# MoE row buffers in DRAM: the up-front clearing of x_rows and y_rows and its semaphore waits

A Trainium2 kernel in raw Bass, reviewed for correctness before it was run.

## The reference

~~~python
import jax, jax.numpy as jnp
from jax import lax
import numpy as np
D_MODEL = 1024
BATCH = 1
SEQ = 256
DEPTH = 1
DEC_BATCH = 1
DEC_SEQ = 64
PAST_LEN = 512
CHUNK = 64
N_META = 16
Q_BLOCK = 128
M_HEADS = 4
M_DK = D_MODEL // M_HEADS
M_DV = D_MODEL // M_HEADS
M_QK = M_HEADS * M_DK
M_V = M_HEADS * M_DV
CONV_W = 4
A_HEADS = 8
NOPE_DIM = 128
ROPE_DIM = 64
V_HEAD = 128
Q_LORA = 3 * D_MODEL // 8
KV_LORA = D_MODEL // 4
ROPE_THETA = 10000.0
ATTN_SCALE = (NOPE_DIM + ROPE_DIM) ** -0.5
N_EXPERTS = 32
TOP_K = 4
D_FF = D_MODEL
SWIGLU_LIMIT = 7.0
SWIGLU_ALPHA = 1.702
MOE_BLOCK = 128
EPS = 1e-6
IN_SIZES = (2 * M_QK, M_V, M_V, M_HEADS, M_HEADS, Q_LORA, KV_LORA, ROPE_DIM, D_MODEL, D_MODEL)
IN_SPLITS = tuple(int(s) for s in np.cumsum(IN_SIZES)[:-1])
D_IN = int(sum(IN_SIZES))
kernel_name = 'hybrid_mlstm_mla_moe_stream_step'
def rmsnorm(x, g):
    xf = x.astype(jnp.float32)
    y = xf * lax.rsqrt(jnp.mean(xf * xf, axis=-1, keepdims=True) + EPS)
    return (y * g.astype(jnp.float32)).astype(x.dtype)
def rope(x, pos):
    half = x.shape[-1] // 2
    freqs = ROPE_THETA ** (-jnp.arange(half, dtype=jnp.float32) / half)
    ang = pos.astype(jnp.float32)[:, None] * freqs[None, :]
    shape = (ang.shape[0],) + (1,) * (x.ndim - 3) + (half,)
    cos = jnp.cos(ang).reshape(shape)
    sin = jnp.sin(ang).reshape(shape)
    xf = x.astype(jnp.float32)
    x1, x2 = xf[..., :half], xf[..., half:]
    return jnp.concatenate([x1 * cos - x2 * sin, x1 * sin + x2 * cos], axis=-1).astype(x.dtype)
def causal_conv(u, buf, w, b):
    xp = jnp.concatenate([buf.astype(u.dtype), u], axis=1)
    t = u.shape[1]
    out = b
    for j in range(CONV_W):
        out = out + xp[:, j:j + t] * w[j]
    return out, xp[:, xp.shape[1] - (CONV_W - 1):]
def mlstm_chunk(C, n, m, q, k, v, ig, lf):
    L = q.shape[1]
    b = jnp.swapaxes(jnp.cumsum(lf, axis=1), 1, 2)
    it = jnp.swapaxes(ig, 1, 2)
    causal = jnp.tril(jnp.ones((L, L), dtype=bool))
    d = jnp.where(causal, b[..., :, None] - b[..., None, :] + it[..., None, :], -jnp.inf)
    inter = b + m[..., None]
    m_t = jnp.maximum(inter, jnp.max(d, axis=-1))
    w_intra = jnp.exp(d - m_t[..., None])
    w_inter = jnp.exp(inter - m_t)
    s = jnp.einsum('blhd,bshd->bhls', q, k) * w_intra
    num = (jnp.einsum('bhls,bshe->blhe', s, v)
           + jnp.swapaxes(w_inter, 1, 2)[..., None] * jnp.einsum('blhd,bhde->blhe', q, C))
    qn = jnp.sum(s, axis=-1) + w_inter * jnp.einsum('blhd,bhd->bhl', q, n)
    den = jnp.maximum(jnp.abs(qn), jnp.exp(-m_t))
    h = num / jnp.swapaxes(den, 1, 2)[..., None]
    m_new = m_t[..., -1]
    w_prev = jnp.exp(b[..., -1] + m - m_new)
    w_k = jnp.exp(b[..., -1:] - b + it - m_new[..., None])
    C_new = w_prev[..., None, None] * C + jnp.einsum('bhs,bshd,bshe->bhde', w_k, k, v)
    n_new = w_prev[..., None] * n + jnp.einsum('bhs,bshd->bhd', w_k, k)
    return h, C_new, n_new, m_new
def mlstm_scan(C, n, m, q, k, v, ig, lf):
    B, T = q.shape[0], q.shape[1]
    nc = T // CHUNK
    def to_chunks(a):
        return jnp.moveaxis(a.reshape((B, nc, CHUNK) + a.shape[2:]), 1, 0)
    def step(carry, xs):
        h, C1, n1, m1 = mlstm_chunk(carry[0], carry[1], carry[2], *xs)
        return (C1, n1, m1), h
    (C, n, m), hs = lax.scan(step, (C, n, m), tuple(to_chunks(a) for a in (q, k, v, ig, lf)))
    h = jnp.moveaxis(hs, 0, 1).reshape((B, T) + hs.shape[3:])
    return h, C, n, m
def mla_attend(q_lat, q_rope, lat, kr, mask):
    s = (jnp.einsum('bqhr,bkr->bhqk', q_lat, lat)
         + jnp.einsum('bqhp,bkp->bhqk', q_rope, kr)).astype(jnp.float32) * ATTN_SCALE
    s = jnp.where(mask, s, -jnp.inf)
    p = jax.nn.softmax(s, axis=-1).astype(lat.dtype)
    return jnp.einsum('bhqk,bkr->bqhr', p, lat)
def moe(x2, w_router, b_router, w_gu, b_gu, w_dn, b_dn):
    M = x2.shape[0]
    logits = (x2 @ w_router).astype(jnp.float32) + b_router.astype(jnp.float32)
    top_v, top_i = lax.top_k(logits, TOP_K)
    gates = jax.nn.softmax(top_v, axis=-1)
    A = M * TOP_K
    flat_e = top_i.reshape(A)
    order = jnp.argsort(flat_e)
    se = flat_e[order]
    stok = order // TOP_K
    sgate = gates.reshape(A)[order]
    counts = jnp.zeros((N_EXPERTS,), jnp.int32).at[flat_e].add(1)
    pcounts = (counts + MOE_BLOCK - 1) // MOE_BLOCK * MOE_BLOCK
    start = jnp.cumsum(counts) - counts
    pend = jnp.cumsum(pcounts)
    pstart = pend - pcounts
    dest = pstart[se] + jnp.arange(A, dtype=jnp.int32) - start[se]
    n_blk = -(-A // MOE_BLOCK) + N_EXPERTS
    xs = jnp.zeros((n_blk * MOE_BLOCK, x2.shape[1]), x2.dtype).at[dest].set(x2[stok])
    blk_e = jnp.minimum(jnp.searchsorted(pend, jnp.arange(n_blk, dtype=jnp.int32) * MOE_BLOCK, side='right'),
                        N_EXPERTS - 1)
    def expert_block(args):
        xb, e = args
        gu = xb @ w_gu[e] + b_gu[e]
        gate = jnp.minimum(gu[:, :D_FF], SWIGLU_LIMIT)
        up = jnp.clip(gu[:, D_FF:], -SWIGLU_LIMIT, SWIGLU_LIMIT)
        hid = (up + 1.0) * gate * jax.nn.sigmoid(SWIGLU_ALPHA * gate)
        return hid @ w_dn[e] + b_dn[e]
    ys = lax.map(expert_block, (xs.reshape(n_blk, MOE_BLOCK, x2.shape[1]), blk_e))
    ys = ys.reshape(n_blk * MOE_BLOCK, x2.shape[1])
    return jnp.zeros_like(x2).at[stok].add(ys[dest] * sgate[:, None].astype(x2.dtype))
def trunk_layer(x, rope_pos, conv_buf, C0, n0, m0, lat_past, kr_past, prompt, lw):
    (g_mix, w_in, b_if, w_conv, b_conv, g_mh, w_proj_a, g_q, g_kv, w_uq, w_uk, w_uv, w_proj_b,
     w_out, g_ffn, w_router, b_router, w_gu, b_gu, w_dn, b_dn) = lw
    B, T, _ = x.shape
    z = rmsnorm(x, g_mix) @ w_in
    qk_pre, v_m, o_m, i_pre, f_pre, c_q, c_kv, k_r, g_a, g_b = jnp.split(z, IN_SPLITS, axis=-1)
    qk, new_buf = causal_conv(qk_pre, conv_buf, w_conv, b_conv)
    qk = jax.nn.silu(qk).astype(jnp.float32)
    q_m = qk[..., :M_QK].reshape(B, T, M_HEADS, M_DK)
    k_m = qk[..., M_QK:].reshape(B, T, M_HEADS, M_DK) * (M_DK ** -0.5)
    v_h = v_m.astype(jnp.float32).reshape(B, T, M_HEADS, M_DV)
    ig = i_pre.astype(jnp.float32) + b_if[:M_HEADS].astype(jnp.float32)
    lf = jax.nn.log_sigmoid(f_pre.astype(jnp.float32) + b_if[M_HEADS:].astype(jnp.float32))
    C0 = C0.astype(jnp.float32)
    n0 = n0.astype(jnp.float32)
    m0 = m0.astype(jnp.float32)
    if prompt:
        h0, C, n, m = mlstm_chunk(C0, n0, m0, q_m[:, :N_META], k_m[:, :N_META], v_h[:, :N_META],
                                  ig[:, :N_META], lf[:, :N_META])
        h1, C, n, m = mlstm_scan(C, n, m, q_m[:, N_META:], k_m[:, N_META:], v_h[:, N_META:],
                                 ig[:, N_META:], lf[:, N_META:])
        hm = jnp.concatenate([h0, h1], axis=1)
    else:
        hm, C, n, m = mlstm_chunk(C0, n0, m0, q_m, k_m, v_h, ig, lf)
    hm = hm * lax.rsqrt(jnp.mean(hm * hm, axis=-1, keepdims=True) + EPS)
    hm = (hm * g_mh.astype(jnp.float32).reshape(M_HEADS, M_DV)).reshape(B, T, M_V).astype(x.dtype)
    y_a = (hm * jax.nn.sigmoid(o_m)) @ w_proj_a
    q = (rmsnorm(c_q, g_q) @ w_uq).reshape(B, T, A_HEADS, NOPE_DIM + ROPE_DIM)
    q_nope = q[..., :NOPE_DIM]
    q_rope = rope(q[..., NOPE_DIM:], rope_pos)
    q_lat = jnp.einsum('bthn,rhn->bthr', q_nope, w_uk)
    lat = rmsnorm(c_kv, g_kv)
    kr = rope(k_r, rope_pos)
    if prompt:
        p = jnp.arange(T)
        kc = jnp.where(p < N_META, -1, (p - N_META) // CHUNK)
        o_meta = mla_attend(q_lat[:, :N_META], q_rope[:, :N_META], lat, kr,
                            jnp.broadcast_to(kc[None, :] < 0, (N_META, T)))
        nb = (T - N_META) // Q_BLOCK
        def blocks(a):
            return jnp.swapaxes(a[:, N_META:].reshape((B, nb, Q_BLOCK) + a.shape[2:]), 0, 1)
        def attend_block(args):
            ql, qr, bi = args
            qc = (bi * Q_BLOCK + jnp.arange(Q_BLOCK)) // CHUNK
            return mla_attend(ql, qr, lat, kr, kc[None, :] <= qc[:, None])
        o_fr = lax.map(attend_block, (blocks(q_lat), blocks(q_rope), jnp.arange(nb)))
        o_fr = jnp.swapaxes(o_fr, 0, 1).reshape(B, T - N_META, A_HEADS, KV_LORA)
        o_lat = jnp.concatenate([o_meta, o_fr], axis=1)
    else:
        keys_lat = jnp.concatenate([lat_past.astype(lat.dtype), lat], axis=1)
        keys_kr = jnp.concatenate([kr_past.astype(kr.dtype), kr], axis=1)
        o_lat = mla_attend(q_lat, q_rope, keys_lat, keys_kr, jnp.ones((T, keys_lat.shape[1]), dtype=bool))
    o_v = jnp.einsum('bthr,rhv->bthv', o_lat, w_uv).reshape(B, T, A_HEADS * V_HEAD)
    y_b = o_v @ w_proj_b
    mixed = jax.nn.sigmoid(g_a) * y_a + jax.nn.sigmoid(g_b) * y_b
    x = x + mixed @ w_out
    f = moe(rmsnorm(x, g_ffn).reshape(B * T, D_MODEL), w_router, b_router, w_gu, b_gu, w_dn, b_dn)
    x = x + f.reshape(B, T, D_MODEL)
    return x, (lat, kr, C, n, m, new_buf)
def setup_inputs(seed: int = 0) -> dict:
    key = jax.random.key(seed)
    ks = iter(jax.random.split(key, 40))
    def nrm(shape, scale):
        return jax.random.normal(next(ks), shape, jnp.float32) * scale
    def gain(shape):
        return 1.0 + nrm(shape, 0.01)
    b_if = jnp.concatenate([nrm((DEPTH, M_HEADS), 0.1),
                            jnp.linspace(3.0, 6.0, M_HEADS)[None, :] + nrm((DEPTH, M_HEADS), 0.1)], axis=-1)
    return {
        'x_prompt': nrm((BATCH, SEQ, D_MODEL), 1.0),
        'x_sample': nrm((DEC_BATCH, DEC_SEQ, D_MODEL), 1.0),
        'cache_kv_latent': nrm((DEPTH, DEC_BATCH, PAST_LEN, KV_LORA), 1.0),
        'cache_k_rope': nrm((DEPTH, DEC_BATCH, PAST_LEN, ROPE_DIM), 1.0),
        'state_mlstm_C': nrm((DEPTH, DEC_BATCH, M_HEADS, M_DK, M_DV), 0.02),
        'state_mlstm_n': nrm((DEPTH, DEC_BATCH, M_HEADS, M_DK), 0.1),
        'state_mlstm_m': nrm((DEPTH, DEC_BATCH, M_HEADS), 1.0),
        'state_conv': nrm((DEPTH, DEC_BATCH, CONV_W - 1, 2 * M_QK), 1.0),
        'meta_tokens': nrm((N_META, D_MODEL), 1.0),
        'g_mix_norm': gain((DEPTH, D_MODEL)),
        'w_in': nrm((DEPTH, D_MODEL, D_IN), D_MODEL ** -0.5),
        'b_if': b_if,
        'w_conv': nrm((DEPTH, CONV_W, 2 * M_QK), CONV_W ** -0.5),
        'b_conv': nrm((DEPTH, 2 * M_QK), 0.01),
        'g_mh_norm': gain((DEPTH, M_V)),
        'w_proj_a': nrm((DEPTH, M_V, D_MODEL), M_V ** -0.5),
        'g_q_norm': gain((DEPTH, Q_LORA)),
        'g_kv_norm': gain((DEPTH, KV_LORA)),
        'w_uq': nrm((DEPTH, Q_LORA, A_HEADS * (NOPE_DIM + ROPE_DIM)), Q_LORA ** -0.5),
        'w_uk': nrm((DEPTH, KV_LORA, A_HEADS, NOPE_DIM), KV_LORA ** -0.5),
        'w_uv': nrm((DEPTH, KV_LORA, A_HEADS, V_HEAD), KV_LORA ** -0.5),
        'w_proj_b': nrm((DEPTH, A_HEADS * V_HEAD, D_MODEL), (A_HEADS * V_HEAD) ** -0.5),
        'w_out': nrm((DEPTH, D_MODEL, D_MODEL), D_MODEL ** -0.5),
        'g_ffn_norm': gain((DEPTH, D_MODEL)),
        'w_router': nrm((DEPTH, D_MODEL, N_EXPERTS), D_MODEL ** -0.5),
        'b_router': nrm((DEPTH, N_EXPERTS), 0.01),
        'w_gate_up': nrm((DEPTH, N_EXPERTS, D_MODEL, 2 * D_FF), D_MODEL ** -0.5),
        'b_gate_up': nrm((DEPTH, N_EXPERTS, 2 * D_FF), 0.01),
        'w_down': nrm((DEPTH, N_EXPERTS, D_FF, D_MODEL), D_FF ** -0.5),
        'b_down': nrm((DEPTH, N_EXPERTS, D_MODEL), 0.01),
        'g_final_norm': gain((D_MODEL,)),
    }
def reference(x_prompt, x_sample, cache_kv_latent, cache_k_rope, state_mlstm_C, state_mlstm_n, state_mlstm_m,
              state_conv, meta_tokens, g_mix_norm, w_in, b_if, w_conv, b_conv, g_mh_norm, w_proj_a, g_q_norm,
              g_kv_norm, w_uq, w_uk, w_uv, w_proj_b, w_out, g_ffn_norm, w_router, b_router, w_gate_up, b_gate_up,
              w_down, b_down, g_final_norm):
    B, S = x_prompt.shape[0], x_prompt.shape[1]
    DB, DS = x_sample.shape[0], x_sample.shape[1]
    PL = cache_kv_latent.shape[2]
    xp = jnp.concatenate([jnp.broadcast_to(meta_tokens.astype(x_prompt.dtype)[None], (B, N_META, D_MODEL)),
                          x_prompt], axis=1)
    pos_p = jnp.arange(N_META + S)
    pos_s = N_META + PL + jnp.arange(DS)
    xs = x_sample
    p_states = []
    s_states = []
    for l in range(DEPTH):
        lw = (g_mix_norm[l], w_in[l], b_if[l], w_conv[l], b_conv[l], g_mh_norm[l], w_proj_a[l], g_q_norm[l],
              g_kv_norm[l], w_uq[l], w_uk[l], w_uv[l], w_proj_b[l], w_out[l], g_ffn_norm[l], w_router[l],
              b_router[l], w_gate_up[l], b_gate_up[l], w_down[l], b_down[l])
        xp, ps = trunk_layer(xp, pos_p, jnp.zeros((B, CONV_W - 1, 2 * M_QK), xp.dtype),
                             jnp.zeros((B, M_HEADS, M_DK, M_DV), jnp.float32),
                             jnp.zeros((B, M_HEADS, M_DK), jnp.float32),
                             jnp.zeros((B, M_HEADS), jnp.float32), None, None, True, lw)
        xs, ss = trunk_layer(xs, pos_s, state_conv[l], state_mlstm_C[l], state_mlstm_n[l], state_mlstm_m[l],
                             cache_kv_latent[l], cache_k_rope[l], False, lw)
        p_states.append(ps)
        s_states.append(ss)
    p_lat = jnp.stack([st[0] for st in p_states])
    p_kr = jnp.stack([st[1] for st in p_states])
    p_C = jnp.stack([st[2] for st in p_states])
    p_n = jnp.stack([st[3] for st in p_states])
    p_m = jnp.stack([st[4] for st in p_states])
    p_conv = jnp.stack([st[5] for st in p_states])
    s_lat = jnp.stack([st[0] for st in s_states])
    s_kr = jnp.stack([st[1] for st in s_states])
    s_C = jnp.stack([st[2] for st in s_states])
    s_n = jnp.stack([st[3] for st in s_states])
    s_m = jnp.stack([st[4] for st in s_states])
    s_conv = jnp.stack([st[5] for st in s_states])
    y_prompt = rmsnorm(xp[:, N_META:], g_final_norm)
    y_sample = rmsnorm(xs, g_final_norm)
    return (y_prompt, y_sample, p_lat, p_kr, p_C, p_n, p_m, p_conv, s_lat, s_kr, s_C, s_n, s_m, s_conv)
_drawn_inputs = setup_inputs
def setup_inputs(seed=0):
    import zlib
    import numpy as np
    out = dict(_drawn_inputs(seed))
    spreads = {}
    factors = {'state_mlstm_m': 3.537,
     'b_conv': 2.704,
     'g_mh_norm': 23.921,
     'g_q_norm': 6.674,
     'g_kv_norm': 4.318,
     'b_gate_up': 24.776,
     'b_down': 86.053,
     'g_final_norm': 194.046,
     'cache_kv_latent': 8.0,
     'cache_k_rope': 8.0,
     'g_ffn_norm': 4.466,
     'b_router': 12.244}
    for name, (base, spread) in spreads.items():
        noise = np.random.default_rng([zlib.crc32(name.encode()), seed]).standard_normal(out[name].shape)
        drawn = base * np.exp(spread * noise) if base else spread * noise
        out[name] = __import__('jax').numpy.asarray(drawn.astype(out[name].dtype))
    for name, factor in factors.items():
        out[name] = (out[name] * factor).astype(out[name].dtype)
    return out
~~~

## The kernel before

This version passed the check below.

Parts that the change does not touch are left out, as marked.

~~~python
import concourse.bass as bass
import numpy as np
from concourse import mybir
from contextlib import ExitStack
F32 = mybir.dt.float32
I32 = mybir.dt.int32
U32 = mybir.dt.uint32
ALU = mybir.AluOpType
ACT = mybir.ActivationFunctionType
AX = mybir.AxisListType
D = 1024
KD = D // 128
TS, TM, TX = 64, 16, 256
TP = TM + TX
NT = TS + TP
PAST = 512
ROWS = [(0, 128), (128, 128), (256, NT - 256)]
CHUNKS = [(0, 64), (64, 16)] + [(80 + 64 * c, 64) for c in range(4)]
KEYS = [(64, 128), (192, 128), (320, 16), (0, 64)]
MH, AH = 4, 8
NOPE, ROPE, KVL, QL = 128, 64, 256, 384
NE, TOPK, BLK = 32, 4, 64
MAXB = NE + NT * TOPK // BLK
NB1 = MAXB + 2
SCALE = float(np.float32((NOPE + ROPE) ** -0.5))
EPS = 1e-6
LIMIT, ALPHA = 7.0, 1.702
NEG = -1e30
CONST_AT = {}
# ... lines 30 to 34 left out
CONST_N = _at
def constants():
# ... lines 37 to 58 left out
    put("expert", np.tile(np.arange(NE), (128, 1)))
    put("block", np.tile(np.arange(NB1), (128, 1)))
    put("lane", np.arange(128)[:, None] - 32 * np.arange(4)[None, :])
    return c
PANELS = (["ifq", "kv"] + [f"qk{i}" for i in range(4)] + ["v0", "v1", "o0", "o1", "uq0", "uq1", "ukuv"]
          + [f"g{i}" for i in range(4)] + ["pa0", "pa1", "pb0", "pb1", "wo0", "wo1"])
SLOT = 4096
UPSLOT, DNSLOT = [4, 5, 3, 0], [1, 2]
# ... lines 67 to 115 left out
JOBS = job_list()
JOB = {name: n for n, name in enumerate(JOBS)}
# ... lines 118 to 120 left out
def build(nc, i, o, x_rows_dram, y_rows_dram):
    with ExitStack() as ctx:
        def sb(name, shape, dt=F32):
            return ctx.enter_context(nc.sbuf_tensor(name, shape, dt))
        def sem(name):
            return ctx.enter_context(nc.semaphore(name))
# ... lines 127 to 176 left out
        R_IG, R_LF, R_B, R_A, R_MX, R_WI, R_DN, R_WK = (rows4[:, n, :] for n in range(8))
# ... lines 178 to 184 left out
        C = r3(r_c[:, 0:2056], 8)
# ... lines 186 to 232 left out
        firsti = small(NE)
        pick = r3(small(4 * BLK), 4)
        xg = r3(r_kv[:, 0:512], 8)
        hidT = r3(r_kv[:, 512:1024], 4)
# ... lines 237 to 240 left out
        hid = r_v[:, 0:512]
        xrow = r_v[0:BLK, 1216:2240]
        yrow = r_xt[:, 1280:1792]
        def up_w(c):
# ... lines 245 to 248 left out
        NVEC = 109
        banks = [ctx.enter_context(nc.psum_tensor(f"bank{b}", [128, 512], F32)) for b in range(8)]
# ... lines 251 to 279 left out
        desti_set, blocks_out, x_sent = sem("desti_set"), sem("blocks_out"), sem("x_sent")
        yrow_free, zero_set, rows_zeroed = sem("yrow_free"), sem("zero_set"), sem("rows_zeroed")
        fin_y = [sem(f"fin_y{t}") for t in range(3)]
        dve_step, act_step = sem("dve_step"), sem("act_step")
# ... lines 284 to 334 left out
        def _(sp):
# ... lines 336 to 360 left out
            sp.dma_start(C[:, :, 0:256], i["state_mlstm_C"][0, 0].rearrange("h (b p) e -> p (h b) e", p=128)
                         ).then_inc(ld_mem, 16)
            sp.dma_start(b_router_b[:, :], i["b_router"].broadcast_to([128, NE])).then_inc(ld_mem, 16)
            for p in range(4, len(PANELS)):
                filled(sp, *last_job[PANELS[p - 4]])
# ... lines 366 to 382 left out
            filled(sp, "yb", 7)
            sp.dma_start(g_ffn_b, i["g_ffn_norm"].broadcast_to([128, D])).then_inc(ld_late, 16)
            sp.dma_start(up_w(2), gu[:, 0, 4:6, :]).then_inc(chunk_in[2], 16)
            sp.dma_start(up_w(3), gu[:, 0, 6:8, :]).then_inc(chunk_in[3], 16)
# ... lines 387 to 390 left out
            sp.dma_start(w_rt, i["w_router"][0].rearrange("(k p) e -> p k e", p=128)).then_inc(ld_late, 16)
            sp.dma_start(g_fin_b, i["g_final_norm"].rearrange("(a d) -> a d", a=1).broadcast_to([128, D])
                         ).then_inc(ld_late, 16)
            sp.dma_start(dn_w(0), dn[:, 0, 0:4, :]).then_inc(chunk_in[4], 16)
            sp.dma_start(dn_w(1), dn[:, 0, 4:8, :]).then_inc(chunk_in[5], 16)
            sp.wait_ge(moe_tab, 1)
            with sp.Fori(1, NE) as e:
                before = sp.value_load(firsti[0:1, bass.ds(e, 1)].bitcast(I32), min_val=0, max_val=MAXB)
                for c in range(4):
                    sp.wait_ge(m_up, before * 4 + c + 1)
# ... lines 401 to 407 left out
        def _(pe):
# ... lines 409 to 685 left out
            def tokens_turned():
                for k in range(8):
                    ins = turn(xt_bank[:, BLK * k:BLK * k + BLK], xrow[:, 128 * k:128 * k + 128])
                ins.then_inc(m_gath, 1)
            pe.wait_ge(moe_tab, 1)
            taken(pe, "cnt")
            for t in range(3):
                taken(pe, "pos", t)
                for s in range(2):
                    taken(pe, "bd", t, s)
            nb = pe.value_load(nbi[0:1, 0:1].bitcast(I32), min_val=NE, max_val=MAXB)
            pe.wait_ge(m_xrow, 16)
            tokens_turned()
            with pe.Fori(0, nb) as b:
                e = pe.value_load(bei[0:1, bass.ds(b, 1)].bitcast(I32), min_val=0, max_val=NE - 1)
                def half(bank, t):
                    return bank[BLK * t:BLK * t + BLK, :]
                pe.wait_ge(m_pick, b + 1)
                for q in range(4):
# ... lines 705 to 733 left out
                for c in range(2):
                    pe.wait_ge(chunk_in[4 + c], 16 * e + 16)
                    w = dn_w(c)
                    for j in range(4):
                        for t in range(2):
                            ins = pe.matmul(half(out_bank, t), hidT[:, j, BLK * c:BLK * c + BLK],
                                            w[:, j, 512 * t:512 * t + 512], start=(c == 0 and j == 0),
                                            stop=(c == 1 and j == 3), skip_group_check=True)
                    ins.then_inc(m_down, 1)
        @block.scalar
        def _(act):
# ... lines 745 to 750 left out
                n = JOB[name]
                ins.then_inc(bank_free[n % 8], 1)
                act.wait_ge(bank_free[n % 8], n // 8 + 1)
            def signal(ins, s, v):
                ins.then_inc(s, 1)
                act.wait_ge(s, v)
            def copy(out, src, scale=1.0):
                return act.activation(out, src, ACT.Copy, scale=scale)
            act.wait_ge(ld_x, 80)
            for t, (_, n) in enumerate(ROWS):
                signal(act.activation(xn_rows[0:n, t, :], x_rows[0:n, t, :], ACT.Square, accum_out=ss[0:n, t:t + 1]),
                       rms_s, t + 1)
            for t, (_, n) in enumerate(ROWS):
                act.wait_ge(rms_v, t + 1)
                signal(act.activation(ss[0:n, t:t + 1], ss[0:n, t:t + 1], ACT.Sqrt), rms_s, 4 + t)
            filled(act, "vecT")
            take(copy(vec[:, 0:NVEC], bank(("vecT",))[:, 0:NVEC]), "vecT")
            filled(act, "convT")
            take(copy(convst[:, :, :], bank(("convT",))[:, 0:48].rearrange("p (j c) -> p j c", j=3)), "convT")
            for n in range(3):
                filled(act, "cq", n)
                signal(act.activation(sq[:, n, :], bank(("cq", n))[:, 0:NT], ACT.Square), cq_ready, n + 1)
                take(copy(cq[:, n, :], bank(("cq", n))[:, 0:NT], vec[:, V_GQ + n:V_GQ + n + 1]), "cq", n)
            for n in range(2):
                filled(act, "ckv", n)
                signal(act.activation(sq[:, 3 + n, :], bank(("ckv", n))[:, 0:NT], ACT.Square), cq_ready, n + 4)
                take(copy(lat[:, n, :], bank(("ckv", n))[:, 0:NT]), "ckv", n)
            filled(act, "kr")
            take(copy(kr_raw, bank(("kr",))[0:64, 0:NT]), "kr")
            for n, r in enumerate((rq, rk)):
                act.wait_ge(low_v, n + 1)
                signal(act.activation(r, r, ACT.Sqrt), low_s, n + 1)
            act.wait_ge(lg_d, 1)
            signal(act.activation(R_MX, R_A, ACT.Exp), lg_a, 1)
            act.wait_ge(lg_d, 2)
            signal(act.activation(R_MX, R_MX, ACT.Ln), lg_a, 2)
            act.wait_ge(gates_x, 1)
            step(act.activation(R_WI, R_WI, ACT.Exp, scale=-1.0))
            step(act.activation(R_DN, R_DN, ACT.Exp, scale=-1.0))
            signal(act.activation(R_WK, R_WK, ACT.Exp), gates4, 1)
            def sigmoid_qk(n):
                act.wait_ge(conv_done, n + 1)
                if n >= 2:
                    act.wait_ge(qk_ready, n - 1)
                signal(act.activation(sig[:, n % 2, :], qk[:, n, :], ACT.Sigmoid), sig_ready, n + 1)
            act.wait_ge(pad_set, 1)
            for n in range(16):
                if n == 8:
                    for t, (c0, m) in enumerate(KEYS):
                        filled(act, "kvrow", t)
                        take(copy(kvrow[0:m, t, :], bank(("kvrow", t))[0:m, 0:320]), "kvrow", t)
                filled(act, "qk", n)
                if n >= 2:
                    act.wait_ge(conv_done, n - 1)
                    act.wait_ge(tail_done, n - 1)
                p = bank(("qk", n))
                step(copy(u_pad[:, n % 2, 0:3], convst[:, :, n]))
                step(copy(u_pad[:, n % 2, 3:67], p[:, 0:64]))
                take(copy(u_pad[:, n % 2, 70:342], p[:, 64:NT]), "qk", n)
                if n:
                    sigmoid_qk(n - 1)
            sigmoid_qk(15)
            for h in range(4):
                filled(act, "wi", h)
                take(copy(wib[:, h, :], bank(("wi", h))[:, 0:NT]), "wi", h)
                step(copy(wprev[:, h, 0:1], wib[:, h, 63:64]))
                signal(copy(wprev[:, h, 1:6], wib[:, h, 79:NT:64]), wprev_ready, h + 1)
            for n in range(8):
                filled(act, "v", n)
                take(copy(vT[:, n, :], bank(("v", n))[:, 0:NT]), "v", n)
            filled(act, "convrow")
            take(copy(tailrow[:, :], bank(("convrow",))[0:96, 0:128]), "convrow")
            for n in range(8):
                filled(act, "o", n)
                take(act.activation(oT[:, n, :], bank(("o", n))[:, 0:NT], ACT.Sigmoid), "o", n)
            for h in range(4):
                taken(act, "mx", h)
            taken(act, "cols")
            for c, (c0, m) in enumerate(CHUNKS):
                if c:
                    taken(act, "s", c - 1)
                for h in range(4):
                    signal(act.activation(wexp[0:m, h, 0:m], emat[0:m, h, c0:c0 + m], ACT.Exp,
                                          bias=colT[0:m, c, 0, h:h + 1]), e_ready, 4 * c + h + 1)
                if c >= 2:
                    filled(act, "upd", c - 2, 7)
                for s in range(2):
                    filled(act, "krow", c, s)
                    p = bank(("krow", c, s))
                    h = 2 * s
                    step(copy(krow[0:m, c % 2, 256 * h:256 * h + 256], p[0:m, 0:256], colT[0:m, c, 2, h:h + 1]))
                    take(copy(krow[0:m, c % 2, 256 * h + 256:256 * h + 512], p[0:m, 256:512],
                              colT[0:m, c, 2, h + 1:h + 2]), "krow", c, s)
                for s in range(2):
                    filled(act, "vrow", c, s)
                    v = vrow[0:m, c % 2, :].rearrange("p (h e) -> p h e", h=4)[:, 2 * s:2 * s + 2, 0:256]
                    take(copy(v, bank(("vrow", c, s))[0:m, :].rearrange("p (h e) -> p h e", h=2)), "vrow", c, s)
                if c >= 2:
                    filled(act, "hT", c - 2)
                elif c == 1:
                    act.wait_ge(rows_zeroed, 16 * 17)
                for h in range(4):
                    filled(act, "num", c, h)
                    p = bank(("num", c, h))
                    step(act.activation(junk[0:m, 0:256], p[0:m, 0:256], ACT.Square, accum_out=hs[0:m, 0, h:h + 1]))
                    take(copy(num[0:m, c % 2, h, :], p[0:m, 0:257]), "num", c, h)
                act.wait_ge(hs_v, c + 1)
                signal(act.activation(hs[0:m, 4, :], hs[0:m, 3, :], ACT.Sqrt), hs_s, c + 1)
                if c in (0, 5):
                    filled(act, "nT", c)
                    take(copy(nrow[:, c // 5, :], bank(("nT", c))[0:8, 0:128]), "nT", c)
            for t in range(4):
                filled(act, "cacheT", t)
                p = bank(("cacheT", t))
                step(copy(cache_lat[:, :, 128 * t:128 * t + 128], p[:, 0:256].rearrange("p (r t) -> p r t", r=2)))
                take(copy(cache_kr[:, 128 * t:128 * t + 128], p[0:64, 256:384]), "cacheT", t)
            for hp in range(4):
                filled(act, "ukT", hp)
                take(copy(ukT[:, :, :], bank(("ukT", hp))[:, :].rearrange("p (h r) -> p h r", h=2)), "ukT", hp)
                for n in range(4):
                    filled(act, "ql", hp, n)
                    for j, (dst, src) in enumerate(by_chunk(qlat[:, n % 2, :], n // 2, bank(("ql", hp, n))[:, 0:NT])):
                        if j < 2:
                            step(copy(dst, src))
                        else:
                            take(copy(dst, src), "ql", hp, n)
                for c in range(7):
                    if c < 6:
                        u, m = 6 * hp + c, CHUNKS[c][1]
                        act.wait_ge(pmax, u + 1)
                        if u >= 2:
                            filled(act, "pT", (u - 2) // 6, (u - 2) % 6, 1 if (u - 2) % 6 == 0 else 0)
                        parts = [(0, PAST), (PAST, TS)] if c == 0 else [(0, CHUNKS[c][0] + m - TS)]
                        for p, (at, n) in enumerate(parts):
                            take(act.activation(prob[0:2 * m, u % 2, at:at + n], bank(("sc", hp, c, p))[0:2 * m, 0:n],
                                                ACT.Exp, bias=st[0:2 * m, u % 2, 3:4], scale=SCALE,
                                                accum_out=st[0:2 * m, u % 2, 4 + p:5 + p]), "sc", hp, c, p)
                    if c:
                        u, (c0, m) = 6 * hp + c - 1, CHUNKS[c - 1]
                        n = c0 + m - TS
                        if u >= 2:
                            filled(act, "ol", (u - 2) // 6, (u - 2) % 6)
                        filled(act, "pT", hp, c - 1, 0)
                        p = bank(("pT", hp, c - 1, 0))[:, :].rearrange("p (k q) -> p k q", k=4)
                        if c == 1:
                            take(copy(pT[:, u % 2, 0:4, :], p), "pT", hp, 0, 0)
                            filled(act, "pT", hp, 0, 1)
                            take(copy(pT[0:64, u % 2, 4, :], bank(("pT", hp, 0, 1))[0:64, 0:128]), "pT", hp, 0, 1)
                        else:
                            f, rest = n // 128, n % 128
                            if f:
                                step(copy(pT[:, u % 2, 0:f, 0:2 * m], p[:, 0:f, 0:2 * m]))
                            take(copy(pT[0:rest, u % 2, f, 0:2 * m], p[0:rest, f, 0:2 * m]), "pT", hp, c - 1, 0)
                for h in (0, 1):
                    filled(act, "ov", hp, h)
                    take(copy(ovT[:, 2 * hp + h, :], bank(("ov", hp, h))[:, 0:NT]), "ov", hp, h)
            for n in range(16):
                filled(act, "g", n)
                take(act.activation(gates[:, n, :], bank(("g", n))[:, 0:NT], ACT.Sigmoid), "g", n)
            for t, (_, n) in enumerate(ROWS):
                taken(act, "out", t, 0)
                taken(act, "out", t, 1)
                signal(act.activation(x2[0:n, t, :], x1[0:n, t, :], ACT.Square, accum_out=ss[0:n, 8 + t:9 + t]),
                       x1_ss, t + 1)
                act.wait_ge(x1_v, t + 1)
                signal(act.activation(ss[0:n, 8 + t:9 + t], ss[0:n, 8 + t:9 + t], ACT.Sqrt), x1_s, t + 1)
            for t, (c0, m) in enumerate(ROWS):
                for s in range(2):
                    filled(act, "x2T", t, s)
                    take(copy(x2T[:, 4 * s:4 * s + 4, c0:c0 + m],
                              bank(("x2T", t, s))[:, 0:4 * m].rearrange("p (k t) -> p k t", k=4)), "x2T", t, s)
            for t, (_, n) in enumerate(ROWS):
                act.wait_ge(gate_x, t + 1)
                signal(act.activation(gate[0:n, t, 0:4], gate[0:n, t, 0:4], ACT.Exp, accum_out=gsum[0:n, t:t + 1]),
                       gate_e, t + 1)
            act.wait_ge(moe_tab, 1)
            nb = act.value_load(nbi[0:1, 0:1].bitcast(I32), min_val=NE, max_val=MAXB)
            def tokens():
                return copy(xg[:, :, :], banks[0][:, :].rearrange("p (k s) -> p k s", k=8))
            act.wait_ge(m_gath, 1)
            signal(tokens(), m_xg, 1)
            with act.Fori(0, nb) as b:
                act.wait_ge(m_gt, b + 1)
                act.activation(sg, gt, ACT.Sigmoid, scale=ALPHA).then_inc(m_sig, 1)
                act.wait_ge(m_gath, b + 2)
                tokens().then_inc(m_xg, 1)
                act.wait_ge(m_turn, b + 1)
                copy(hidT[:, :, :], banks[1][:, :].rearrange("p (j s) -> p j s", j=4)).then_inc(m_hidT, 1)
                act.wait_ge(m_down, 2 * b + 2)
                act.wait_ge(yrow_free, b + 1)
                copy(yrow, banks[4][:, :]).then_inc(m_yrow, 1)
                act.wait_ge(m_yrow, b + 1)
                act.wait_ge(moe_tab, 1)
                act.nop()
            for t, (_, n) in enumerate(ROWS):
                act.wait_ge(fin_v, 2 * t + 1)
                signal(act.activation(x2[0:n, t, :], x1[0:n, t, :], ACT.Square, accum_out=ss[0:n, 12 + t:13 + t]),
                       fin_ss, t + 1)
                act.wait_ge(fin_v, 2 * t + 2)
                signal(act.activation(ss[0:n, 12 + t:13 + t], ss[0:n, 12 + t:13 + t], ACT.Sqrt), fin_s, t + 1)
        @block.vector
        def _(dve):
# ... lines 953 to 979 left out
            for t, (c0, m) in enumerate(ROWS):
                for s in range(2):
                    filled(dve, "xT", t, s)
                    g = vec[:, V_GMIX + 4 * s:V_GMIX + 4 * s + 4].unsqueeze(2).broadcast_to([128, 4, m])
                    take(tt(xT[:, 4 * s:4 * s + 4, c0:c0 + m],
                            bank(("xT", t, s))[:, 0:4 * m].rearrange("p (k t) -> p k t", k=4), g, ALU.mult),
# ... lines 986 to 1063 left out
            for c, (c0, m) in enumerate(CHUNKS):
# ... lines 1065 to 1071 left out
                for h in range(4):
                    q = qk[:, 2 * h:2 * h + 2, q0:q0 + m]
                    ins = tt(q, q, wib[:, h:h + 1, c0:c0 + m].broadcast_to([128, 2, m]), ALU.mult)
                    if h < 3:
                        step(ins)
# ... lines 1077 to 1185 left out
                step(dve.max_index(topi[0:m, t, :].bitcast(U32), top[0:m, t, :], logit[0:m, t, :]))
                step(dve.tensor_copy(topif[0:m, t, :], topi[0:m, t, :].bitcast(U32)))
                for k in range(4):
                    step(ts(onehot[0:m, t, k, :], cst("expert")[0:m, :], topif[0:m, t, k:k + 1], ALU.is_equal))
                c = chosen[0:m, t, :]
                step(tt(c, onehot[0:m, t, 0, :], onehot[0:m, t, 1, :], ALU.add))
                step(tt(c, c, onehot[0:m, t, 2, :], ALU.add))
                signal(tt(c, c, onehot[0:m, t, 3, :], ALU.add), chosen_set, t + 1)
                signal(ts(gate[0:m, t, 0:4], top[0:m, t, 0:4], top[0:m, t, 0:1], ALU.subtract), gate_x, t + 1)
            for t, (_, m) in enumerate(ROWS):
                filled(dve, "pos", t)
                take(dve.tensor_copy(posm[0:m, t, :], bank(("pos", t))[0:m, 0:NE]), "pos", t)
            filled(dve, "cnt")
            cnt = bank(("cnt",))[:, 0:NE]
            step(ts(nblk, cnt, float(BLK), ALU.is_gt, 1.0, ALU.add))
            more = range(2 * BLK, NT, BLK)
            for n in more:
                ins = stt(nblk, cnt, float(n), nblk, ALU.is_gt, ALU.add)
                if n == more[-1]:
                    take(ins, "cnt")
                else:
                    step(ins)
            step(dve.tensor_tensor_scan(pend, cst("ones")[:, 0:NE], nblk, 0.0, ALU.mult, ALU.add))
            step(tt(start, pend, nblk, ALU.subtract))
            for t, (_, m) in enumerate(ROWS):
                step(stt(posm[0:m, t, :], start[0:m, :], float(BLK), posm[0:m, t, :], ALU.mult, ALU.add))
                for k in range(4):
                    step(dve.tensor_tensor_reduce(t32[0:m, :], onehot[0:m, t, k, :], posm[0:m, t, :], 1.0, 0.0,
                                                  ALU.mult, ALU.add, dest[0:m, t, k:k + 1]))
                signal(dve.tensor_copy(desti[0:m, t, :].bitcast(U32), dest[0:m, t, :]), desti_set, t + 1)
            cmp = r_o[:, 0:NB1 * NE].rearrange("p (b e) -> p b e", e=NE)
            step(tt(cmp, cst("block").unsqueeze(2).broadcast_to([128, NB1, NE]),
                    pend.unsqueeze(1).broadcast_to([128, NB1, NE]), ALU.is_ge))
            step(dve.tensor_reduce(be, cmp, AX.X, ALU.add))
            step(ts(be, be, float(NE - 1), ALU.min))
            step(dve.tensor_copy(bei[0:1, :].bitcast(I32), be[0:1, :]))
            step(ts(start[0:1, :], start[0:1, :], 1.0, ALU.subtract, 0.0, ALU.max))
            step(dve.tensor_copy(firsti[0:1, :].bitcast(I32), start[0:1, :]))
            signal(dve.tensor_copy(nbi[0:1, 0:1].bitcast(I32), pend[0:1, NE - 1:NE]), moe_tab, 1)
            for t, (_, m) in enumerate(ROWS):
                dve.wait_ge(gate_e, t + 1)
                step(dve.reciprocal(gsum[0:m, t:t + 1], gsum[0:m, t:t + 1]))
                step(ts(gate[0:m, t, 0:4], gate[0:m, t, 0:4], gsum[0:m, t:t + 1], ALU.mult))
                g = gmat[0:m, t, :]
                step(ts(g, onehot[0:m, t, 0, :], gate[0:m, t, 0:1], ALU.mult))
                for k in (1, 2, 3):
                    ins = stt(g, onehot[0:m, t, k, :], gate[0:m, t, k:k + 1], g, ALU.mult, ALU.add)
                    if k < 3:
                        step(ins)
                    else:
                        signal(ins, gates_set, t + 1)
            for t, (c0, m) in enumerate(ROWS):
                filled(dve, "gT", t)
                take(dve.tensor_copy(gateT[:, c0:c0 + m], bank(("gT", t))[0:NE, 0:m]), "gT", t)
            for t, (_, m) in enumerate(ROWS):
                for s in range(2):
                    filled(dve, "bd", t, s)
                    x = x1[0:m, t, 512 * s:512 * s + 512]
                    take(tt(x, bank(("bd", t, s))[0:m, :], x, ALU.add), "bd", t, s)
            dve.wait_ge(stored, 16 * 14)
            nb = dve.value_load(nbi[0:1, 0:1].bitcast(I32), min_val=NE, max_val=MAXB)
            dve.wait_ge(moe_tab, 1)
            lane = cst("lane").unsqueeze(2).broadcast_to([128, 4, BLK])
            signal(ts(pick[:, :, :], lane, be[:, 0:1], ALU.is_equal), m_pick, 1)
            with dve.Fori(0, nb) as b:
                dve.wait_ge(m_gate, b + 1)
                ts(gt, banks[2][:, :], LIMIT, ALU.min).then_inc(m_gt, 1)
                ts(pick[:, :, :], lane, be[:, bass.ds(dve.snap(b + 1), 1)], ALU.is_equal).then_inc(m_pick, 1)
                dve.wait_ge(m_up, 4 * b + 4)
                ts(up, banks[3][:, :], LIMIT, ALU.min, -LIMIT, ALU.max).then_inc(m_dve, 1)
                dve.wait_ge(m_sig, b + 1)
                dve.wait_ge(m_gt, b + 1)
                tt(gt, gt, sg, ALU.mult).then_inc(m_dve, 1)
                dve.wait_ge(m_dve, 2 * b + 2)
                stt(hid, up, 1.0, gt, ALU.add, ALU.mult).then_inc(m_hid, 1)
                dve.wait_ge(m_hid, b + 1)
                dve.wait_ge(m_pick, b + 2)
                dve.wait_ge(moe_tab, 1)
                dve.nop()
            for t, (_, m) in enumerate(ROWS):
                dve.wait_ge(fin_y[t], 64)
                for k in range(4):
                    y = ring[0:m, (4 * t + k) * D:(4 * t + k + 1) * D]
                    ins = stt(x1[0:m, t, :], y, gate[0:m, t, k:k + 1], x1[0:m, t, :], ALU.mult, ALU.add)
                    if k < 3:
                        step(ins)
                    else:
                        signal(ins, fin_v, 2 * t + 1)
                r = ss[0:m, 12 + t:13 + t]
                dve.wait_ge(fin_ss, t + 1)
                signal(ts(r, r, 1.0 / D, ALU.mult, EPS, ALU.add), fin_v, 2 * t + 2)
                dve.wait_ge(fin_s, t + 1)
                step(dve.reciprocal(r, r))
                signal(stt(x1[0:m, t, :], x1[0:m, t, :], r, g_fin_b[0:m, :], ALU.mult, ALU.mult), fin_out, t + 1)
        @block.gpsimd
        def _(pool):
            pool.memset(u_pad[:, :, 67:70], 0.0).then_inc(pad_set, 1)
            zero = r_c[0:BLK, 3084:3084 + D]
            pool.memset(zero, 0.0).then_inc(zero_set, 1)
            pool.wait_ge(zero_set, 1)
            pool.dma_start(y_rows_dram[NE * BLK:MAXB * BLK, :].rearrange("(b s) d -> s b d", s=BLK),
                           zero.unsqueeze(1).broadcast_to([BLK, MAXB - NE, D])).then_inc(rows_zeroed, 16)
            filled(pool, "xT", 2, 1)
            ones = vrow.rearrange("p c (h e) -> p c h e", h=4)[:, :, :, 256]
            pool.memset(ones, 1.0).then_inc(ones_set, 1)
            for n in range(16):
                b0, b1 = (MAXB + 1) * n // 16, (MAXB + 1) * (n + 1) // 16
                pool.dma_start(x_rows_dram[b0 * BLK:b1 * BLK, :].rearrange("(b s) d -> s b d", s=BLK),
                               zero.unsqueeze(1).broadcast_to([BLK, b1 - b0, D])).then_inc(rows_zeroed, 16)
                taken(pool, "qk", n)
                pool.tensor_copy(tail[:, 0, :, n], u_pad[:, n % 2, 64:67])
                pool.tensor_copy(tail[:, 1, :, n], u_pad[:, n % 2, 339:342]).then_inc(tail_done, 1)
            def store(dst, src, s=stored):
                pool.dma_start(dst, src).then_inc(s, 16)
            for t, (c0, m) in enumerate(KEYS):
                taken(pool, "kvrow", t)
                if t < 3:
                    store(o["p_lat"][0, 0, c0 - TS:c0 - TS + m, :], kvrow[0:m, t, 0:256])
                    store(o["p_kr"][0, 0, c0 - TS:c0 - TS + m, :], kvrow[0:m, t, 256:320])
                else:
                    store(o["s_lat"][0, 0], kvrow[0:m, t, 0:256])
                    store(o["s_kr"][0, 0], kvrow[0:m, t, 256:320])
            taken(pool, "convrow")
            for w, name in enumerate(("s_conv", "p_conv")):
                store(o[name][0, 0].rearrange("j (c p) -> (j c) p", p=128), tailrow[48 * w:48 * w + 48, :])
            pool.wait_ge(gates_x, 1)
            for w, name in enumerate(("s_m", "p_m")):
                pool.dma_start(o[name][0].rearrange("b h -> h b"), mst[:, 8 - 2 * w:9 - 2 * w],
                               allow_slow_non_contiguous=True).then_inc(stored, 16)
            for c, w in ((0, "s"), (5, "p")):
                for n in range(8):
                    taken(pool, "upd", c, n)
                store(o[w + "_C"][0, 0].rearrange("h (b p) e -> p (h b) e", p=128), C[:, :, 0:256], stored_c)
                taken(pool, "nT", c)
                store(o[w + "_n"][0, 0].rearrange("h (b p) -> (h b) p", p=128), nrow[:, c // 5, :])
            pool.wait_ge(rows_zeroed, 16 * 17)
            for t, (_, m) in enumerate(ROWS):
                pool.wait_ge(desti_set, t + 1)
                for k in range(4):
                    pool.indirect_dma_start(
                        x_rows_dram[:, :], bass.IndirectOffsetOnAxis(ap=desti[0:m, t, k:k + 1].bitcast(U32), axis=0),
                        x2[0:m, t, :], None).then_inc(x_sent, 16)
            pool.wait_ge(x_sent, 16 * 12)
            pool.dma_start(xrow, x_rows_dram[0:BLK, :]).then_inc(m_xrow, 16)
            pool.wait_ge(moe_tab, 1)
            nb = pool.value_load(nbi[0:1, 0:1].bitcast(I32), min_val=NE, max_val=MAXB)
            pool.sem_inc(yrow_free, 1)
            with pool.Fori(0, nb) as b:
                src = x_rows_dram[bass.ds(pool.snap(b * BLK + BLK), BLK), :]
                dst = y_rows_dram[bass.ds(pool.snap(b * BLK), BLK), :]
                pool.wait_ge(m_gath, b + 1)
                pool.dma_start(xrow, src).then_inc(m_xrow, 16)
                pool.wait_ge(m_yrow, b + 1)
                pool.wait_ge(moe_tab, 1)
                for h in range(2):
                    pool.dma_start(dst[:, 512 * h:512 * h + 512], yrow[BLK * h:BLK * h + BLK, :]).then_inc(m_store, 16)
                pool.wait_ge(m_store, 32 * b + 32)
                pool.sem_inc(yrow_free, 1)
            pool.wait_ge(m_store, 32 * nb)
            pool.wait_ge(m_xrow, 16 * nb + 16)
            word = u_pad[0:1, 0, 67:68]
            pool.tensor_tensor(word, word, word, ALU.add).then_inc(blocks_out, 1)
            pool.wait_ge(blocks_out, 1)
            for t, (_, m) in enumerate(ROWS):
                for k in range(4):
                    pool.indirect_dma_start(
                        ring[0:m, (4 * t + k) * D:(4 * t + k + 1) * D], None, y_rows_dram[:, :],
                        bass.IndirectOffsetOnAxis(ap=desti[0:m, t, k:k + 1].bitcast(U32), axis=0)
                    ).then_inc(fin_y[t], 16)
            for t in range(3):
                pool.wait_ge(fin_out, t + 1)
                if t == 0:
                    store(o["y_s"][0], x1[0:64, 0, :])
                    store(o["y_p"][0, 0:48, :], x1[80:128, 0, :])
                elif t == 1:
                    store(o["y_p"][0, 48:176, :], x1[:, 1, :])
                else:
                    store(o["y_p"][0, 176:256, :], x1[0:80, 2, :])
            pool.wait_ge(stored, 16 * 18)
            pool.wait_ge(stored_c, 32)
            pool.wait_ge(x_sent, 16 * 12)
INS = ["x_prompt", "x_sample", "cache_kv_latent", "cache_k_rope", "state_mlstm_C", "state_mlstm_n", "state_mlstm_m",
       "state_conv", "meta_tokens", "g_mix_norm", "w_in", "b_if", "w_conv", "b_conv", "g_mh_norm", "w_proj_a",
       "g_q_norm", "g_kv_norm", "w_uq", "w_uk", "w_uv", "w_proj_b", "w_out", "g_ffn_norm", "w_router", "b_router",
       "w_gate_up", "b_gate_up", "w_down", "b_down", "g_final_norm"]
OUTS = [("y_p", (1, TX, D)), ("y_s", (1, TS, D)), ("p_lat", (1, 1, TP, KVL)), ("p_kr", (1, 1, TP, ROPE)),
        ("p_C", (1, 1, 4, 256, 256)), ("p_n", (1, 1, 4, 256)), ("p_m", (1, 1, 4)), ("p_conv", (1, 1, 3, 2048)),
        ("s_lat", (1, 1, TS, KVL)), ("s_kr", (1, 1, TS, ROPE)), ("s_C", (1, 1, 4, 256, 256)), ("s_n", (1, 1, 4, 256)),
        ("s_m", (1, 1, 4)), ("s_conv", (1, 1, 3, 2048))]
def kernel(**inputs):
    import concourse.bacc as bacc
    from concourse.bass_utils import run_bass_kernel_spmd as run
    nc = bacc.Bacc("TRN2", target_bir_lowering=False, num_devices=1)
    arrays, i, o = {}, {}, {}
    for name in INS:
        arrays["in_" + name] = np.ascontiguousarray(inputs[name])
    arrays["in_consts"] = constants()
    for name, a in arrays.items():
        i[name[3:]] = nc.dram_tensor(name, a.shape, F32, kind="ExternalInput").ap()
    for name, shape in OUTS:
        o[name] = nc.dram_tensor("out_" + name, shape, F32, kind="ExternalOutput").ap()
    x_rows_dram = nc.dram_tensor("x_rows", ((MAXB + 1) * BLK, D), F32).ap()
    y_rows_dram = nc.dram_tensor("y_rows", (MAXB * BLK, D), F32).ap()
    build(nc, i, o, x_rows_dram, y_rows_dram)
    r = run(nc, [arrays], core_ids=[0])
    return tuple(r.results[0]["out_" + name] for name, _ in OUTS)
~~~

## The change

The change removes the background clearing of the two DRAM scratch tensors used by the expert blocks. The token scatter writes the rows of `x_rows_dram` that belong to tokens, and the block loop writes the rows of `y_rows_dram` that the final gather fetches. The clearing DMAs, one for y and sixteen for x, and the two waits on `rows_zeroed` therefore go. This saves DMA traffic of about 19 MB and frees the Pool queue during the convolution phase.

~~~diff
--- before.py
+++ after.py
@@ -847,9 +847,9 @@
                     take(copy(v, bank(("vrow", c, s))[0:m, :].rearrange("p (h e) -> p h e", h=2)), "vrow", c, s)
                 if c >= 2:
                     filled(act, "hT", c - 2)
                 elif c == 1:
-                    act.wait_ge(rows_zeroed, 16 * 17)
+                    pass
                 for h in range(4):
                     filled(act, "num", c, h)
                     p = bank(("num", c, h))
                     step(act.activation(junk[0:m, 0:256], p[0:m, 0:256], ACT.Square, accum_out=hs[0:m, 0, h:h + 1]))
@@ -1282,17 +1282,12 @@
             pool.memset(u_pad[:, :, 67:70], 0.0).then_inc(pad_set, 1)
             zero = r_c[0:BLK, 3084:3084 + D]
             pool.memset(zero, 0.0).then_inc(zero_set, 1)
             pool.wait_ge(zero_set, 1)
-            pool.dma_start(y_rows_dram[NE * BLK:MAXB * BLK, :].rearrange("(b s) d -> s b d", s=BLK),
-                           zero.unsqueeze(1).broadcast_to([BLK, MAXB - NE, D])).then_inc(rows_zeroed, 16)
             filled(pool, "xT", 2, 1)
             ones = vrow.rearrange("p c (h e) -> p c h e", h=4)[:, :, :, 256]
             pool.memset(ones, 1.0).then_inc(ones_set, 1)
             for n in range(16):
-                b0, b1 = (MAXB + 1) * n // 16, (MAXB + 1) * (n + 1) // 16
-                pool.dma_start(x_rows_dram[b0 * BLK:b1 * BLK, :].rearrange("(b s) d -> s b d", s=BLK),
-                               zero.unsqueeze(1).broadcast_to([BLK, b1 - b0, D])).then_inc(rows_zeroed, 16)
                 taken(pool, "qk", n)
                 pool.tensor_copy(tail[:, 0, :, n], u_pad[:, n % 2, 64:67])
                 pool.tensor_copy(tail[:, 1, :, n], u_pad[:, n % 2, 339:342]).then_inc(tail_done, 1)
             def store(dst, src, s=stored):
@@ -1317,9 +1312,8 @@
                     taken(pool, "upd", c, n)
                 store(o[w + "_C"][0, 0].rearrange("h (b p) e -> p (h b) e", p=128), C[:, :, 0:256], stored_c)
                 taken(pool, "nT", c)
                 store(o[w + "_n"][0, 0].rearrange("h (b p) -> (h b) p", p=128), nrow[:, c // 5, :])
-            pool.wait_ge(rows_zeroed, 16 * 17)
             for t, (_, m) in enumerate(ROWS):
                 pool.wait_ge(desti_set, t + 1)
                 for k in range(4):
                     pool.indirect_dma_start(
~~~

## The check

The check is the build for the chip, then a run in the instruction-level simulator with its race detector on. The run must end, and the outputs must be finite and agree with the reference within bounds. The ways it can end:

A. it passes
B. a data race: two accesses to the same memory (SBUF, PSUM or DRAM) that nothing orders, a PSUM bank conflict among them
C. a semaphore race: a wait that different increments can meet, or an increment or clear that is not ordered with a wait and can change what the wait sees
D. deadlock or hang: instructions wait on each other for ever, whether the build finds the cycle, the simulator stops, or the run times out
E. NaN or inf turns up in an output or on the way
F. wrong values: finite, but they differ from the reference by more than the check allows
G. a read of memory that was never written or still holds another tile's data, or an access out of bounds
H. the build refuses the kernel: no space, an operand or instruction that the hardware rules do not allow, or a check of the builder such as low-precision accumulation
I. the chip stops the program with an error

## The review, before the run

**Semaphores.** Seventeen DMAs raised `rows_zeroed`, and both visible waits asked for `16 * 17`. All the increments and both visible waits go together, so the shown code cannot starve on it. A further wait in the omitted lines is unlikely. `x_sent` still gets 3 × 4 × 16 = 192 = `16 * 12`. `m_xrow` still gets 16 from the prologue plus 16 per trip, matching `16 * nb + 16`. `yrow_free` and `m_store` are untouched.

**SBUF region of `zero`.** `r_c[0:BLK, 3084:3084 + D]` appears to share space with the odd half of `num`, which would explain the old ACT wait at `c == 1`. No DMA reads `zero` any more, so only the memset must precede ACT's write. Pool passes `pool.wait_ge(zero_set, 1)` before any `tail_done` increment. ACT waits on `tail_done` inside the qk loop, long before chunk 1. The order holds.

**DRAM ordering.** The scatter into `x_rows_dram` precedes the first read through `pool.wait_ge(x_sent, 16 * 12)`. Block stores to `y_rows_dram` precede the gathers through `m_store` and `blocks_out`. The removed DMAs leave no unordered pair behind.

**Contents of `x_rows_dram`.** This place deserves the least trust. The tensor is internal DRAM with (MAXB + 1) × 64 = 54 × 64 = 3456 rows. After the change only the scatter writes it: 336 tokens × 4 = 1344 rows. Every expert gets at least one block, because `nblk` starts as `(cnt > 64) + 1`, so nb ≥ 32.

The loop reads whole blocks with `pool.dma_start(xrow, src)`, at least 2048 rows. At least 704 of those rows were therefore never written. On average an expert has 42 tokens in its 64-row block, so the first read, `x_rows_dram[0:BLK, :]`, almost surely holds unwritten rows.

The prefetch makes this independent of routing. The last trip reads block `b + 1 = nb`, to which no token is sent. ACT still turns it into `xg` after `act.wait_ge(m_gath, b + 2)`. That block is entirely unwritten, and unwritten memory holds NaN in the simulator.

**Spread of the NaN.** `xrow` holds tokens on partitions, and `turn(xt_bank[...], xrow[...])` transposes it on the PE. The Trainium skill's TensorE page describes this as a matmul of the data against an identity, contracting over partitions, here tokens. Done as ordinary arithmetic, 0 × NaN puts NaN into every token column of the block.

If the transpose only moves data, the NaN stays in the padding columns of `xg`. It then passes through the gate and up matmuls. The kernel turns `hid` over tokens a second time. Nothing masks padding rows.

In the confined case the final gather picks only `desti` rows, so outputs could stay finite. Non-finite values would still run through PE, ACT and DVE, and a simulator that checks instruction data for finite values stops there.

**`y_rows_dram`.** Blocks nb to 52 are now never written. `desti` addresses only occupied rows, so the gathers do not fetch them. However, their source access pattern is the whole `y_rows_dram[:, :]`, and the old code cleared exactly the blocks from NE up. A checker that inspects the whole pattern would object here too, but later than at x.

**Other points.** Offsets stay in range: nb ≤ 53, so the prefetch stays within 54 blocks. No shape, dtype, bank or matmul flag changes. Finite wrong values would need unwritten DRAM to hold finite junk that reaches real rows, which neither routing nor fill supports. The remaining doubt is whether the stop is reported as an unwritten read at the DMA or as NaN in the computation.

Chances: A 12%, B 2%, C 1%, D 2%, E 55%, F 2%, G 25%, H 0.5%, I 0.5%.

Forecast: E

## The result

The version produced NaN or inf.

~~~text
NonfiniteError: x_rows has 37888 nan elements, 57.8125%
~~~

## The repair

A later version passed the same check. Against the failing version:

~~~diff
--- before.py
+++ after.py
@@ -842,19 +842,19 @@
                     take(copy(krow[0:m, c % 2, 256 * h + 256:256 * h + 512], p[0:m, 256:512],
                               colT[0:m, c, 2, h + 1:h + 2]), "krow", c, s)
                 for s in range(2):
                     filled(act, "vrow", c, s)
                     v = vrow[0:m, c % 2, :].rearrange("p (h e) -> p h e", h=4)[:, 2 * s:2 * s + 2, 0:256]
                     take(copy(v, bank(("vrow", c, s))[0:m, :].rearrange("p (h e) -> p h e", h=2)), "vrow", c, s)
                 if c >= 2:
                     filled(act, "hT", c - 2)
                 elif c == 1:
-                    pass
+                    act.wait_ge(rows_zeroed, 16 * 16)
                 for h in range(4):
                     filled(act, "num", c, h)
                     p = bank(("num", c, h))
                     step(act.activation(junk[0:m, 0:256], p[0:m, 0:256], ACT.Square, accum_out=hs[0:m, 0, h:h + 1]))
                     take(copy(num[0:m, c % 2, h, :], p[0:m, 0:257]), "num", c, h)
                 act.wait_ge(hs_v, c + 1)
                 signal(act.activation(hs[0:m, 4, :], hs[0:m, 3, :], ACT.Sqrt), hs_s, c + 1)
                 if c in (0, 5):
                     filled(act, "nT", c)
@@ -1281,18 +1281,21 @@
         def _(pool):
             pool.memset(u_pad[:, :, 67:70], 0.0).then_inc(pad_set, 1)
             zero = r_c[0:BLK, 3084:3084 + D]
             pool.memset(zero, 0.0).then_inc(zero_set, 1)
             pool.wait_ge(zero_set, 1)
             filled(pool, "xT", 2, 1)
             ones = vrow.rearrange("p c (h e) -> p c h e", h=4)[:, :, :, 256]
             pool.memset(ones, 1.0).then_inc(ones_set, 1)
             for n in range(16):
+                b0, b1 = (MAXB + 1) * n // 16, (MAXB + 1) * (n + 1) // 16
+                pool.dma_start(x_rows_dram[b0 * BLK:b1 * BLK, :].rearrange("(b s) d -> s b d", s=BLK),
+                               zero.unsqueeze(1).broadcast_to([BLK, b1 - b0, D])).then_inc(rows_zeroed, 16)
                 taken(pool, "qk", n)
                 pool.tensor_copy(tail[:, 0, :, n], u_pad[:, n % 2, 64:67])
                 pool.tensor_copy(tail[:, 1, :, n], u_pad[:, n % 2, 339:342]).then_inc(tail_done, 1)
             def store(dst, src, s=stored):
                 pool.dma_start(dst, src).then_inc(s, 16)
             for t, (c0, m) in enumerate(KEYS):
                 taken(pool, "kvrow", t)
                 if t < 3:
                     store(o["p_lat"][0, 0, c0 - TS:c0 - TS + m, :], kvrow[0:m, t, 0:256])
@@ -1307,18 +1310,19 @@
             for w, name in enumerate(("s_m", "p_m")):
                 pool.dma_start(o[name][0].rearrange("b h -> h b"), mst[:, 8 - 2 * w:9 - 2 * w],
                                allow_slow_non_contiguous=True).then_inc(stored, 16)
             for c, w in ((0, "s"), (5, "p")):
                 for n in range(8):
                     taken(pool, "upd", c, n)
                 store(o[w + "_C"][0, 0].rearrange("h (b p) e -> p (h b) e", p=128), C[:, :, 0:256], stored_c)
                 taken(pool, "nT", c)
                 store(o[w + "_n"][0, 0].rearrange("h (b p) -> (h b) p", p=128), nrow[:, c // 5, :])
+            pool.wait_ge(rows_zeroed, 16 * 16)
             for t, (_, m) in enumerate(ROWS):
                 pool.wait_ge(desti_set, t + 1)
                 for k in range(4):
                     pool.indirect_dma_start(
                         x_rows_dram[:, :], bass.IndirectOffsetOnAxis(ap=desti[0:m, t, k:k + 1].bitcast(U32), axis=0),
                         x2[0:m, t, :], None).then_inc(x_sent, 16)
             pool.wait_ge(x_sent, 16 * 12)
             pool.dma_start(xrow, x_rows_dram[0:BLK, :]).then_inc(m_xrow, 16)
             pool.wait_ge(moe_tab, 1)
~~~

## Which parts matter

Each of these was run through the same check:

- only the part of the repair at lines 851 to 851 (from `pass`) of the failing version: deadlocked ("DeadlockException: Deadlock detected! / simulate(): machine quiescent with 21 timeline(s) still parked — deadlock: /   core 0 I-100: parked on SemWait { wait: SyncWait { sync_type: semaphore, id: 172, ant_name: Some("stored_c"), wait_mode: sem_ge_imm, wait_value: Some(32), wait_reg: None }, receive_overhead_ns: 0 }")
- only the part of the repair at lines 1290 to 1290 (from `taken(pool, "qk", n)`) of the failing version: failed with a data race ("RaceCondition: Single-core race (core 0) / WRITE(r_c) without proper synchronization with prior op READ(r_c) that updates rows_zeroed to 240, but this WRITE only waited on rows_zeroed >= 0. The prior op is SDMA packets on SWDGE queue 0 (qPoolDynamic) engines 0,1,2,3,4,5,6,7,8,9,10,11,12,13,14,15 (#14 on engine 0). / Prior Instruction I-5584 :  PL DMACopy out=[dt.float32@x_rows_set+3080192:[[1024, 64], [65536, 3], [1, 1024]]] in=[dt.float32@r_c_set+3084:[[4112, 64], [0, 3], [1, 1024]]] queue=qPoolDynamic mode=Copy oob_is_err=True cce_op=AluOpType.bypass s")
- only the part of the repair at lines 1316 to 1316 (from `for t, (_, m) in enumerate(ROWS):`) of the failing version: deadlocked ("DeadlockException: Deadlock detected! / simulate(): machine quiescent with 23 timeline(s) still parked — deadlock: /   core 0 I-2399: parked on DeviceAcquire { device: Engine { engine: PE, component: WAIT_STAGE }, role: OTHER, parts: DeviceParts { mask: 65535, mode: 0 } }")
- the repair without its part at lines 851 to 851 (from `pass`) of the failing version: failed with a data race ("RaceCondition: Single-core race (core 0) / WRITE(r_c) without proper synchronization with prior op READ(r_c) that updates rows_zeroed to 240, but this WRITE only waited on rows_zeroed >= 0. The prior op is SDMA packets on SWDGE queue 0 (qPoolDynamic) engines 0,1,2,3,4,5,6,7,8,9,10,11,12,13,14,15 (#14 on engine 0). / Prior Instruction I-5584 :  PL DMACopy out=[dt.float32@x_rows_set+3080192:[[1024, 64], [65536, 3], [1, 1024]]] in=[dt.float32@r_c_set+3084:[[4112, 64], [0, 3], [1, 1024]]] queue=qPoolDynamic mode=Copy oob_is_err=True cce_op=AluOpType.bypass s")
- the repair without its part at lines 1290 to 1290 (from `taken(pool, "qk", n)`) of the failing version: deadlocked ("DeadlockException: Deadlock detected! / simulate(): machine quiescent with 21 timeline(s) still parked — deadlock: /   core 0 I-100: parked on SemWait { wait: SyncWait { sync_type: semaphore, id: 172, ant_name: Some("stored_c"), wait_mode: sem_ge_imm, wait_value: Some(32), wait_reg: None }, receive_overhead_ns: 0 }")
- the repair without its part at lines 1316 to 1316 (from `for t, (_, m) in enumerate(ROWS):`) of the failing version: passed the check

## Why

**The fault.** The change deletes the sixteen DMAs that wrote `x_rows_dram` whole:

`pool.dma_start(x_rows_dram[b0 * BLK:b1 * BLK, :].rearrange("(b s) d -> s b d", s=BLK), ...)`

The only writer left in the printed code is the scatter by `desti`, which writes 336 × 4 = 1344 rows. The readers still fetch whole 64-row blocks: `pool.dma_start(xrow, x_rows_dram[0:BLK, :])` before the loop and `pool.dma_start(xrow, src)` inside it. Since `nblk` is at least 1 for each of the 32 experts, at least 2048 rows are laid out in blocks. Padding rows are therefore read without having been written, and the simulator fills such memory with NaN.

**The arithmetic of the message.** 37888 is 57.8125% of 65536, and 65536 = 64 × 1024, which is one block of `x_rows`. 37888 / 1024 = 37 rows. So the reported block had 27 rows written by the scatter and 37 never written. The message names `x_rows` itself, so the stop is at a read of the DRAM rows, before that block reaches the PE or any activation. The prologue read of block 0 is the first such read and fits a first expert with 27 tokens. The message does not name the instruction or the block, so that is the likeliest reading, not a shown one. The prefetched block after the last is excluded, because no token is sent there and it would be 100% NaN.

**What the repair does.** The sixteen clearing DMAs at line 1290 remove the NaN. Each padding row then holds zero, a defined value. This is a cure, not a way round the check. Without this part the other two parts deadlock. `act.wait_ge(rows_zeroed, 16 * 16)` stands before chunk 1's `num` copies, and nothing increments `rows_zeroed`, so ACT never reaches them. The tool lists a parked wait for `stored_c` to reach 32, which fits later chunks never finishing.

The ACT wait at line 851 is needed as soon as the DMAs are back. They read `zero`, which is a slice of `r_c`, while later code writes that storage again. Without the wait, the runs report a write of `r_c` against a read that raises `rows_zeroed` to 240. The printed access pattern agrees: 3080192 = 47 × 65536, and for n = 14 the loop gives b0 = 54 × 14 // 16 = 47 and b1 = 50, three blocks. That DMA is the fifteenth, and 15 × 16 = 240. This part does nothing for the NaN by itself.

The Pool wait before the scatter is not needed for the check: the repair without it passed. The code suggests why. ACT passes its own wait at chunk 1, later copies `nT` for chunk 5, and Pool does `taken(pool, "nT", c)` before the scatter. The clears are thus finished before the scatter by way of ACT. The helper `taken` lies in omitted lines, so this chain is a reading. The wait does state the order directly.

**What was safe to remove.** The clear of `y_rows_dram` is not restored, and the repaired version passes. The gathers fetch only rows named by `desti`, all inside blocks that the loop stores. The wait count falls from 17 × 16 to 16 × 16 for that reason.

**Not settled.** No run shows whether the NaN would have reached an output, because the check stopped at `x_rows`.

## On a chip

Possibly: on a chip the padding rows would hold whatever that DRAM held before, and nothing shown says what that is. The code never gathers padding rows of `y_rows_dram`, so harm to an output would need NaN or inf, left there or computed from what was left there, to cross from padding rows to token rows in a PE transpose: that of `xrow` or, as `m_turn` and `hidT` suggest, that of `hid`. The TensorE page calls such a transpose a matmul with an identity but does not say whether NaN spreads, so nothing shown settles it.

## The review in hindsight

The review named the cause and the right letter. The deciding step was the row count: 1344 rows scattered against whole-block reads of at least 2048, hence "At least 704 of those rows were therefore never written", together with the observation that the first read almost surely holds unwritten rows. The 37 missing rows of 64 in the message match it.

The long part on spread through PE, ACT and DVE was not needed. The stop came on `x_rows` itself, earlier than "NaN in the computation", which was one of the two places the review left open; the other was "an unwritten read at the DMA".

The aside on `y_rows_dram`, "A checker that inspects the whole pattern would object here too", describes a checker that this is not: the repaired version leaves that tensor uncleared and passes. The review had already given the sound reason, that `desti` addresses only occupied rows.

Its guess that `zero` shares storage behind the old ACT wait fits the race reported when the clears return without that wait.

## What to carry to other kernels

When a clear of a scratch buffer is removed, compare the rows that its remaining writers touch with the rows that its readers fetch, padding and prefetched blocks included. A buffer filled by a scatter that leaves rows out and read by whole blocks still needs its clear, or another write of those rows, while one read only by the same indices that were written may not: here x needed it and y did not. A clear, the wait that protects its source storage and the wait counts belong together; restoring the waits alone deadlocked, and restoring the DMAs alone raced.
